# A change to a kernel

A Trainium2 kernel in raw Bass. Each change is traced through the code before it is run; then its result is given, and at the end why.

## The inputs

From the reference program:

~~~python
D_MODEL = 1024
BATCH = 1
SEQ = 256
DEPTH = 1
RET_HEADS = 4
RET_DK = 128
RET_DV = 256
RET_CHUNK = 128
ROPE_BASE = 10000.0
MOBA_HEADS = 8
MOBA_DH = 64
MOBA_BLOCK = 256
MOBA_TOPK = 3
MOBA_QBLOCK = 64
FFN_HIDDEN = ((8 * D_MODEL + 3 * 256 - 1) // (3 * 256)) * 256
RET_QK = RET_HEADS * RET_DK
RET_V = RET_HEADS * RET_DV
MOBA_W = MOBA_HEADS * MOBA_DH
IN_SPLITS = (RET_QK, RET_QK, RET_V, RET_V, MOBA_W, MOBA_W, MOBA_W, D_MODEL, D_MODEL)
IN_COLS = sum(IN_SPLITS)
RMS_EPS = 1e-6
GN_EPS = 1e-5
NEG = -1e30
DEPTH_2 = 2
N_A = DEPTH_2 // 2
N_B = DEPTH_2 - N_A
PLE_DIM = 256
FOX_HEADS = 16
FOX_HEAD_DIM = D_MODEL // FOX_HEADS
FOX_IN = 3 * D_MODEL + FOX_HEADS
FOX_GATE_BIAS = 3.0
MLA_HEADS = 16
QK_NOPE_DIM = 128
QK_ROPE_DIM = 64
V_HEAD_DIM = 128
Q_LORA_RANK = 384
KV_LORA_RANK = 256
ROPE_THETA = 10000.0
D_FF = 2816
BLOCK_Q = 128
LN_EPS = 1e-5
ALPHA = (2 * DEPTH_2) ** 0.25
BETA = (8 * DEPTH_2) ** -0.25
_drawn_inputs = setup_inputs
def setup_inputs(seed=0):
    out = dict(first_inputs(seed))
    for name, value in second_inputs(seed + 1).items():
        if name != "x":
            out[name + "_2"] = value
    return out
def setup_inputs(seed=0):
    import zlib
    import numpy as np
    out = dict(_drawn_inputs(seed))
    spreads = {}
    factors = {'norm1_w': 3.536,
     'q_norm_w': 8.0,
     'k_norm_w': 8.0,
     'norm2_w': 4.273,
     'ple_b_gate_2': 8.0,
     'fox_b_f_2': 44.36,
     'mla_q_norm_2': 8.0,
     'kv_norm_2': 8.0}
    for name, (base, spread) in spreads.items():
        noise = np.random.default_rng([zlib.crc32(name.encode()), seed]).standard_normal(out[name].shape)
        drawn = base * np.exp(spread * noise) if base else spread * noise
        out[name] = __import__('jax').numpy.asarray(drawn.astype(out[name].dtype))
    for name, factor in factors.items():
        out[name] = (out[name] * factor).astype(out[name].dtype)
    return out
~~~

## The kernel

This version passes the check below. Parts that the changes do not touch are left out, as marked.

~~~python
from contextlib import ExitStack
import math
import numpy as np
import concourse.bass as bass
from concourse import mybir
P = 128
T = 2
S = T * P
D = 1024
KD = D // P
CH = 512
RING = 3
UNIT = 2048
F_HID = 2816
HB = 256
FI = F_HID // HB
# ... lines 17 to 29 stand in the diff
ALU = mybir.AluOpType
ACT = mybir.ActivationFunctionType
AX_X = mybir.AxisListType.X
def shape_constants():
    c = {}
    c["ident"] = np.eye(P, dtype=np.float32)
    i = np.arange(P)
# ... lines 37 to 45 left out
    c["decay"] = (dec * RET_DK ** -0.5).reshape(P, RET_H * 3 * P)
    pos = np.arange(S).reshape(T, P).T
    def rope(half, base):
        inv = (base ** (-np.arange(half, dtype=np.float32) / np.float32(half))).astype(np.float32)
        ang = (pos[:, :, None].astype(np.float32) * inv).astype(np.float32)
        return np.cos(ang.astype(np.float64)), np.sin(ang.astype(np.float64))
# ... lines 52 to 60 stand in the diff
    def add(stage, kt, n, halves):
        at.setdefault(stage, []).append(len(units))
        units.append((stage, kt, n, halves))
    def dense(stage, m, k0, kts, c0, n):
        rows = m[k0 * P:(k0 + kts) * P, c0:c0 + n].rearrange("(k p) n -> p k n", p=P)
        a = (kts + 1) // 2
        if kts == 1:
            b = n // 2
            add(stage, kts, n, [((0, 1), (0, b), rows[:, :, 0:b]), ((0, 1), (b, n), rows[:, :, b:n])])
        else:
            add(stage, kts, n, [((0, a), (0, n), rows[:, 0:a, :]), ((a, kts), (0, n), rows[:, a:kts, :])])
    def chunks(stage, m, k, c0, count, n=CH, per=4, first=0):
        for c in range(count):
            for k0 in range(0, k, per):
                dense(f"{stage}{c + first}", m, k0, min(per, k - k0), c0 + c * n, n)
# ... lines 76 to 79 left out
    for name, c0, count in (("rq", 0, 1), ("rk", 512, 1), ("rv", 1024, 2), ("mq", 3072, 1), ("mk", 3584, 1),
                            ("mv", 4096, 1), ("rg", 2048, 2)):
        chunks(name, w_in, KD, c0, count)
    chunks("ga", w_in, KD, 4608, 2)
    chunks("gb", w_in, KD, 5632, 2)
    chunks("ret_out", w["w_ret_out"], KD, 0, 2)
    chunks("moba_out", w["w_moba_out"], 4, 0, 2)
    chunks("w_o", w["w_o"], KD, 0, 2)
# ... lines 88 to 95 stand in the diff
    ffn(2)
    dense("ple_p0", w["ple_w_proj"][0], 0, 2, 0, D)
    chunks("ple_g0", w["ple_w_gate"][0], KD, 0, 2)
    chunks("kv_down", w["kv_w_down"], KD, 0, 1, n=KVL + ROPE_D)
    ffn(3)
    def kv_up(c):
        dense("kv_up", w["kv_w_up"], 0, 2, c * D, D)
    def uq(g):
# ... lines 104 to 123 left out
def build(nc, dram, marks):
    found = {}
    units, unit_at = weight_units(dram)
# ... lines 127 to 132 left out
    with ExitStack() as ctx:
        def sb(name, cols, dt=F32):
            return ctx.enter_context(nc.sbuf_tensor(name, [P, cols], dt))
        sems = {}
        def sem(name):
            sems[name] = ctx.enter_context(nc.semaphore(name))
            return sems[name]
        w_raw = [sb(f"w_raw{s}", UNIT) for s in range(RING)]
        w_hi = [sb(f"w_hi{s}", UNIT, F32R) for s in range(RING)]
# ... lines 142 to 148 stand in the diff
        hTh = sb("hTh", 2 * S, F32R)[:, :].rearrange("p (k n) -> p k n", k=2)
        hTl = sb("hTl", 2 * S, F32R)[:, :].rearrange("p (k n) -> p k n", k=2)
        hLh, hLl = xTh[:, 8:10], xTl[:, 8:10]
        hid = sb("hid", 2 * S)[:, :].rearrange("p (k n) -> p k n", k=2)
        norm_c = hid.rearrange("p k n -> p (k n)")[:, 0:QL]
        tanh = sb("tanh", T * CH)[:, :].rearrange("p (t n) -> p t n", t=T)
        gb = sb("gb", 2 * D)[:, :].rearrange("p (a n) -> p a n", a=2)
# ... lines 156 to 166 left out
        neg_mean, sq_sum, std, rstd = (sb(n, T)[:, :] for n in ("neg_mean", "sq_sum", "std", "rstd"))
        eps = sb("eps", 2)[:, :]
# ... lines 169 to 176 left out
        class Carve:
# ... lines 178 to 183 left out
            def tiles(self, a, n):
                return self(a * n).rearrange("p (a n) -> p a n", a=a)
# ... lines 186 to 201 left out
        mv = c1.tiles(T, 512)
        mo = mqk.rearrange("p (b t) n -> p b t n", b=2)[:, 0]
        rtmp = arena[:, 0:512]
        c1b = carve()
        ro = c1b.tiles(T, D)
        sga = c1b.tiles(T, D)
# ... lines 208 to 214 stand in the diff
        fg = cf.tiles(4, S)[0:FOX_H]
        fo = cf.tiles(T, D)
        fsel_raw = fo.rearrange("p t (h n) -> p (t h) n", n=P)
        cm = carve()
        kT = cm.tiles(MLA_H, S)
        vv = cm.tiles(T, MLA_H * VD)
# ... lines 221 to 231 left out
        bank = [ctx.enter_context(nc.psum_tensor(f"bank{b}", [P, CH], F32))[:, :] for b in range(4)]
        acc_t = ctx.enter_context(nc.psum_tensor("acc", [P, T, D], F32))
        acc = acc_t[:, :, :]
        bank += [acc[:, b // 2, (b % 2) * CH:(b % 2 + 1) * CH] for b in range(4)]
        w_loaded = [sem(f"w_loaded{s}") for s in range(RING)]
        w_hi_done, w_used = sem("w_hi_done"), sem("w_used")
        w_lo_done = [sem(f"w_lo_done{s}") for s in range(RING)]
        pe_done, act_done, dve_done = sem("pe_done"), sem("act_done"), sem("dve_done")
# ... lines 240 to 244 left out
        counts = {"pe_done": 0, "act_done": 0, "dve_done": 0}
# ... lines 246 to 252 left out
        def note(label, name, value):
            assert label not in found, label
            found[label] = (name, value)
        def need(eng, *label):
            if not marks:
                return
            name, value = marks[label]
            if seen.get((eng, name), 0) < value:
                seen[(eng, name)] = value
                ENG[eng].wait_ge(sems[name], value)
# ... lines 263 to 267 left out
        def _(sp):
            def store_x(t):
                sp.dma_start(dram["out"][t * P:(t + 1) * P, :], x[:, t, :]).then_inc(out_stored, 16)
            ENG["sp"] = sp
            def load(u):
                _, kt, n, halves = units[u]
                slot = w_raw[u % RING][:, 0:kt * n].rearrange("p (k n) -> p k n", k=kt)
                if u >= RING:
                    sp.wait_ge(w_lo_done[u % RING], u // RING)
                for (k0, k1), (n0, n1), src in halves:
                    sp.dma_start(slot[:, k0:k1, n0:n1], src).then_inc(w_loaded[u % RING], 16)
            def load_ffn(f):
                u0 = unit_at[f"ffn{f}"][0]
                gate, up, down = ffn_w[f]
                def columns(m, u_slot, need_lo, i):
                    if need_lo is not None:
                        sp.wait_ge(w_lo_done[u_slot], need_lo)
# ... lines 285 to 289 left out
                def down_rows(u_slot, need_lo, i):
                    sp.wait_ge(w_lo_done[u_slot], need_lo)
# ... lines 292 to 317 left out
        def _(pool):
            ENG["pool"] = pool
            pool.memset(eps[:, 0:1], LN_EPS).then_inc(eps_set, 1)
            pool.memset(eps[:, 1:2], RMS_EPS).then_inc(eps_set, 1)
            for u, unit in enumerate(units):
                if unit[0] in POOL_STAGES:
                    cols, slot = unit[1] * unit[2], u % RING
                    pool.wait_ge(w_hi_done, u + 1)
                    pool.tensor_tensor(w_lo[slot][:, 0:cols], w_raw[slot][:, 0:cols],
                                       w_hi[slot][:, 0:cols].bitcast(F32), ALU.subtract).then_inc(w_lo_done[slot], 1)
# ... lines 328 to 333 left out
        for n in ("rope_ret", "rope_mla"):
            const_src[n] = dram[n].rearrange("p (t n) -> p t n", t=T)
        const_src["head_q"] = bcast_rows(dram["q_norm_w"], MOBA_DH)
        const_src["head_k"] = bcast_rows(dram["k_norm_w"], MOBA_DH)
        const_src["fox_b"] = dram["fox_b_f"].rearrange("(h a) -> h a", a=1)
        N_CONST = 16 * len(CONSTS)
# ... lines 340 to 345 stand in the diff
            freed = {b: None for b in range(8)}
            def take(b, label):
                if freed[b]:
                    need("pe", *freed[b])
                freed[b] = label
            def transposes(b, free, label, pairs):
                take(b, free)
                for c, src in pairs:
                    mm = pe.matmul(bank[b][:, c:c + P], src, ident, is_transpose=True, start=True, stop=True)
                mm.then_inc(pe_done, mark("pe_done", *label))
            def mm3(out, ah, al, bh, bl, first, last):
                pe.matmul(out, ah, bh, start=first, stop=False)
                pe.matmul(out, ah, bl, start=False, stop=False)
                return pe.matmul(out, al, bh, start=False, stop=last)
            class Chunk:
# ... lines 361 to 366 left out
                def run(self, *which):
                    last = len(self.us) - 1
                    for t in range(T):
                        if which[0] == 0:
                            take(self.banks[t], ("ev", *self.name, t))
                        for w in which:
                            u, kt = self.us[w], self.kts[w]
                            n = units[u][2]
                            if t == 0:
                                pe.wait_ge(w_lo_done[u % RING], u // RING + 1)
                            wh, wl = (m[u % RING][:, 0:kt * n].rearrange("p (k n) -> p k n", k=kt)
                                      for m in (w_hi, w_lo))
                            cols = slice(0, n) if self.half is None else slice(self.half[1] * CH, (self.half[1] + 1) * CH)
                            for j in range(kt):
# ... lines 381 to 383 left out
                                a, tok = self.slot0 + k, slice(t * P, (t + 1) * P)
                                mm = mm3(bank[self.banks[t]][:, 0:cols.stop - cols.start], self.ah[:, a, tok],
                                         self.al[:, a, tok], wh[:, j, cols], wl[:, j, cols],
                                         w == 0 and j == 0, w == last and j == kt - 1)
                            if t == 0 and w == last:
                                mm.then_inc(pe_done, mark("pe_done", "full", *self.name, 0))
                            if t == 1 and (self.half is None or self.half[1] == 1):
                                mm.then_inc(w_used, 1)
                                if w == last:
                                    note(("full", *self.name, 1), "w_used", u + 1)
                            elif t == 1:
                                mm.then_inc(pe_done, mark("pe_done", "full", *self.name, 1))
            def chunk(stage, banks, src=None, slot0=0, half=None, ready=None):
                c = Chunk(stage, banks, src, slot0, half, ready)
                c.run(*range(len(c.us)))
            def unit_steps(stage, banks, **kw):
                c = Chunk(stage, banks, **kw)
                return [(lambda w=w: c.run(w)) for w in range(len(c.us))]
            def to_xT(site, src, qs_=(0, 1), b0=0, between=None):
                for t in range(T):
                    if t and between:
                        between()
                    for q in qs_:
                        need("pe", *site_ready(site, t, q))
                        transposes(b0 + t * len(qs_) + q - qs_[0], ("xT", site, t, q), ("T", site, t, q),
                                   [(j * P, src[:, t, (4 * q + j) * P:(4 * q + j + 1) * P]) for j in range(4)])
            def need_xT(site, qs_=(0, 1)):
                for t in range(T):
                    for q in qs_:
                        need("pe", "xT", site, t, q)
            def ffn(f, site, mid=None):
# ... lines 415 to 417 left out
                def wide(slot, split, b, ready=False):
                    pe.wait_ge(w_lo_done[slot], split)
                    wh, wl = (w[slot][:, :].rearrange("p (k m n) -> p k m n", k=KD, m=2) for w in (w_hi, w_lo))
                    for m in range(2):
                        for k in range(KD):
# ... lines 423 to 425 left out
                            mm = mm3(bank[b][:, m * S:(m + 1) * S], wh[:, k, m], wl[:, k, m], xTh[:, k], xTl[:, k],
                                     k == 0, k == KD - 1)
                    mm.then_inc(w_used, 1)
                def down(slot, split, hh, hl, first, last, tiles=range(T)):
                    if tiles[0] == 0:
                        pe.wait_ge(w_lo_done[slot], split)
                    wh, wl = (w[slot][:, :].rearrange("p (k n) -> p k n", k=2) for w in (w_hi, w_lo))
                    for t in tiles:
                        tok = slice(t * P, (t + 1) * P)
                        for n in range(2):
                            cols = slice(n * CH, (n + 1) * CH)
                            for k in range(2):
                                mm = mm3(acc[:, t, cols], hh[:, k, tok], hl[:, k, tok], wh[:, k, cols],
                                         wl[:, k, cols], first and k == 0, last and k == 1)
                            if last and (t, n) != (1, 1):
                                mm.then_inc(pe_done, mark("pe_done", "ffn_full", f, t, n))
                    if tiles[-1] == T - 1:
                        mm.then_inc(w_used, 1)
# ... lines 444 to 468 left out
            def attention(name, heads, qk, v, dv, fill):
                def scores(h):
                    take(4 + h % 2, ("exp", name, h))
                    b = bank[4 + h % 2]
                    for t in range(T):
                        c0 = t * P
# ... lines 475 to 482 stand in the diff
                def turn(h):
                    need("pe", "exp", name, h)
                    transposes(6, ("pT", name, h), ("PT", name, h),
                               [(c * P, pr[:, h % 2, c * P:(c + 1) * P]) for c in range(3)])
                def weigh(h):
                    take(7, ("o", name, h))
# ... lines 489 to 503 left out
            def tok(t):
                return slice(t * P, (t + 1) * P)
            def pair(h):
                return slice(64 * (h % 2), 64 * (h % 2) + 64)
# ... lines 508 to 568 left out
            for l in range(2):
# ... lines 570 to 573 left out
                def turn_ckv():
                    for t in range(T):
                        need("pe", "ckv", t)
                        take(2 + t, ("ckvT", t))
                        for c in range(3):
                            src = cq[:, t, c * P:(c + 1) * P] if c < 2 else kr[:, t, :]
                            mm = pe.matmul(bank[2 + t][:, c * P:(c + 1) * P], src, ident, is_transpose=True,
                                           start=True, stop=True)
                        mm.then_inc(pe_done, mark("pe_done", "ckvTf", t))
                ffn(1 + 2 * l, ("raw", 5)[l], turn_ckv if l else None)
                def kv(c):
                    u = unit_at["kv_up"][c]
                    pe.wait_ge(w_lo_done[u % RING], u // RING + 1)
                    wh, wl = (w[u % RING][:, :].rearrange("p (k h a n) -> p k h a n", k=2, h=4, a=2)
# ... lines 588 to 590 left out
                    for i in range(2):
                        take(i, ("kT", c, i))
                        for h in range(2):
                            for k in range(2):
                                mm = mm3(bank[i][:, h * S:(h + 1) * S], wh[:, k, 2 * i + h, 0], wl[:, k, 2 * i + h, 0],
                                         cTh[:, k], cTl[:, k], k == 0, k == 1)
                        mm.then_inc(pe_done, mark("pe_done", "kTf", c, i))
                    for t in range(T):
                        take(2 + t, ("vv", c, t))
                        for k in range(2):
                            mm = mm3(bank[2 + t].rearrange("p (h n) -> p h n", h=4), cTh[:, k, tok(t)],
                                     cTl[:, k, tok(t)], wh[:, k, :, 1], wl[:, k, :, 1], k == 0, k == 1)
                        if t == 0:
                            mm.then_inc(pe_done, mark("pe_done", "vf", c, 0))
                    mm.then_inc(w_used, 1)
# ... lines 606 to 608 left out
                else:
                    to_xT(6, x, b0=4, between=lambda: kv(0))
                if l == 0:
                    need_xT(2)
                    u = unit_at["fox_f"][0]
                    take(4, ("fz",))
# ... lines 615 to 662 stand in the diff
                                   [(j * P, fo[:, t, (4 + j) * P:(5 + j) * P]) for j in range(4)])
                    need_xT("fox", (1,))
                    o0[1]()
                    o1[1]()
                else:
# ... lines 668 to 671 left out
                    for t in range(T):
                        need("pe", "cqn", t)
                        take(6 + t, ("cqT", t))
                        for c in range(3):
                            mm = pe.matmul(bank[6 + t][:, c * P:(c + 1) * P], cq[:, t, c * P:(c + 1) * P], ident,
                                           is_transpose=True, start=True, stop=True)
                        mm.then_inc(pe_done, mark("pe_done", "cqTf", t))
# ... lines 679 to 684 left out
                    def uq(g):
                        u = unit_at["uq"][g]
                        pe.wait_ge(w_lo_done[u % RING], u // RING + 1)
                        wh, wl = (w[u % RING][:, 0:3 * QL].rearrange("p (k n) -> p k n", k=3) for w in (w_hi, w_lo))
                        for t in range(T):
                            take(t, ("qs", g, t))
                            for j in range(3):
                                mm = mm3(bank[t][:, 0:QL], cTh[:, j, tok(t)], cTl[:, j, tok(t)], wh[:, j],
                                         wl[:, j], j == 0, j == 2)
                            if t == 0:
                                mm.then_inc(pe_done, mark("pe_done", "qf", g, 0))
                        mm.then_inc(w_used, 1)
# ... lines 697 to 707 left out
                    def mla_qk(h, t):
                        g, keys = h // 2, slice(0, (t + 1) * P)
# ... lines 710 to 715 left out
                    fill = {s: [] for s in range(MLA_H + 2)}
# ... lines 717 to 747 left out
        def _(act):
            ENG["act"] = act
            for name, dst in CONSTS:
                act.dma_start(dst, const_src[name]).then_inc(const_loaded, 16)
            split = [0]
            def split_to(n):
                while split[0] < min(n, N_UNITS):
                    u = split[0]
                    cols = units[u][1] * units[u][2] or UNIT
                    act.wait_ge(w_loaded[u % RING], 32 * (u // RING + 1))
                    if u >= RING:
                        act.wait_ge(w_used, u - RING + 1)
                    nc.scalar.activation(w_hi[u % RING][:, 0:cols], w_raw[u % RING][:, 0:cols], ACT.Copy)\
                        .then_inc(w_hi_done, 1)
                    split[0] += 1
            def ahead(stage, part=None):
                us = unit_at[stage]
                split_to((us[-1] if part is None else us[part]) + RING)
            def go(label, out, in_, func=ACT.Copy, **kw):
                nc.scalar.activation(out, in_, func, **kw).then_inc(act_done, mark("act_done", *label))
            def xT_evac(site, qs_=(0, 1), slot0=0, b0=0, scale=1.0, tiles=range(T)):
                for t in tiles:
                    for q in qs_:
                        need("act", "T", site, t, q)
                        b = b0 + t * len(qs_) + q - qs_[0]
                        go(("xTh", site, t, q), xTh[:, slot0 + 4 * q:slot0 + 4 * q + 4, t * P:(t + 1) * P],
                           bank[b].rearrange("p (k n) -> p k n", k=4), scale=scale)
            def load_norm(site):
# ... lines 776 to 778 left out
                act.dma_start(gb[:, 0, :], bcast_rows(g, D)).then_inc(gb_loaded, 16)
                act.dma_start(gb[:, 1, :], bcast_rows(b if b is not None else g, D)).then_inc(gb_loaded, 16)
            def spread(site, t, rms=False):
                need("act", *(("sum", site, t) if rms else ("mean", site, t)))
                go((), squares, x[:, t], ACT.Square, bias=0.0 if rms else neg_mean[:, t:t + 1],
                   accum_out=sq_sum[:, t:t + 1])
                act.wait_ge(act_done, counts["act_done"])
# ... lines 786 to 797 stand in the diff
                u0 = unit_at[f"ffn{f}"][0]
                g0 = f * FI
                def split_unit(slot, loaded, used):
                    act.wait_ge(w_loaded[slot], loaded)
                    act.wait_ge(w_used, used)
                    nc.scalar.activation(w_hi[slot][:, :], w_raw[slot][:, :], ACT.Copy).then_inc(w_hi_done, 1)
                def half_tanh(i, used):
                    act.wait_ge(w_used, used)
                    nc.scalar.activation(tanh[:, 0], bank[0], ACT.Tanh, scale=0.5).then_inc(tanh_done, 1)
                def hT_round(i, used, dst):
                    act.wait_ge(hid_done, i + (g0 + 1))
                    if used is not None:
                        act.wait_ge(w_used, used)
                    nc.scalar.activation(dst, hid, ACT.Copy).then_inc(hT_hi, 1)
# ... lines 812 to 834 left out
            def attention(name, heads, scale, fill):
                def exps(h):
                    need("act", "soft", name, h)
                    s = 2 * (h % 4)
                    b = bank[4 + h % 2]
                    for t in range(T):
                        c = slice(0, P) if t == 0 else slice(P, 3 * P)
                        go(("exp", name, h) if t else (), pr[:, h % 2, c], b[:, c], ACT.Exp,
                           bias=negmax[:, s + t:s + t + 1], scale=scale, accum_out=psum_e[:, s + t:s + t + 1])
                def turned(h):
                    need("act", "PT", name, h)
                    go(("pT", name, h), pT[:, h % 2], bank[6][:, 0:3 * P])
                for s in range(heads + 3):
                    for work in fill.get(s - 1, ()):
                        work()
                    if s < heads:
                        exps(s)
                    if 1 <= s <= heads:
                        turned(s - 1)
            def copy_chunk(stage, banks, dst):
                for t in range(T):
                    need("act", "full", stage, t)
                    go(("ev", stage, t), dst(t), bank[banks[t]])
# ... lines 858 to 877 left out
            for n, stage in enumerate(("mq0", "mk0")):
                ahead(stage)
                for t in range(T):
                    need("act", "full", stage, t)
                    go(("ev", stage, t), mqk[:, 2 * n + t], bank[2 * n + t])
                    act.wait_ge(act_done, counts["act_done"])
# ... lines 884 to 910 left out
            def keep_gate(n, c):
                stage, dst = f"{n}{c}", {"ga": sga, "gb": sgb}[n]
# ... lines 913 to 926 left out
            xT_evac("mix", slot0=8, scale=0.5)
            ahead("w_o0")
            ahead("w_o1")
            norm_and_turn(1, rms=True)
            load_norm(2)
            ffn(0)
# ... lines 933 to 939 stand in the diff
                    for t in range(T):
                        need("act", "full", "kv_down0", t)
                        go(("kvsq", t), tanh[:, t, 0:KVL], bank[4 + t][:, 0:KVL], ACT.Square,
                           accum_out=stats[:, t:t + 1])
                def keep_ckv():
# ... lines 945 to 950 left out
                def keep_kv(c):
# ... lines 952 to 956 left out
                    for t in range(T):
                        need("act", "vf", c, t)
                        go(("vv", c, t), vv[:, t, 4 * c * VD:4 * (c + 1) * VD], bank[2 + t])
                if l == 0:
                    norm_and_turn(2, then=lambda t, n=split[0] + 1: split_to(n))
                else:
                    norm_and_turn(6, then=lambda t, n=split[0] + 1: keep_kv(0) if t else split_to(n), b0=4)
# ... lines 964 to 970 stand in the diff
                    act.wait_ge(act_done, counts["act_done"])
# ... lines 972 to 1011 stand in the diff
                    act.dma_start(norm_c[:, 0:QL], bcast_rows(dram["q_norm"], QL)).then_inc(aux_loaded, 16)
                    keep_kv(1)
                    ahead("dq0")
                    for t in range(T):
                        need("act", "full", "dq0", t)
                        go(("cqsq", t), tanh[:, t, 0:QL], bank[4 + t][:, 0:QL], ACT.Square,
# ... lines 1018 to 1044 left out
                    fill = {s: [] for s in range(MLA_H + 2)}
# ... lines 1046 to 1061 left out
                act.dma_start(pb, bcast_rows(dram["ple_b"][l], D)).then_inc(aux_loaded, 16)
# ... lines 1063 to 1077 left out
                if l == 0:
                    load_norm(6)
                    act.dma_start(norm_c[:, 0:KVL], bcast_rows(dram["kv_norm"], KVL)).then_inc(aux_loaded, 16)
        @block.vector
        def _(dve):
            ENG["dve"] = dve
            split = [0]
            def split_to(n):
                while split[0] < min(n, N_UNITS):
                    u = split[0]
                    if units[u][0] not in POOL_STAGES:
                        dve.wait_ge(w_hi_done, u + 1)
                        lo(u % RING, units[u][1] * units[u][2] or UNIT)
                    split[0] += 1
            def lo(slot, cols=UNIT):
                nc.vector.tensor_tensor(w_lo[slot][:, 0:cols], w_raw[slot][:, 0:cols],
                                        w_hi[slot][:, 0:cols].bitcast(F32), ALU.subtract)\
                    .then_inc(w_lo_done[slot], 1)
            def ahead(stage, part=None):
                us = unit_at[stage]
                split_to((us[-1] if part is None else us[part]) + RING)
            def did(ins, *label):
                ins.then_inc(dve_done, mark("dve_done", *label))
            def settle():
                dve.wait_ge(dve_done, counts["dve_done"])
# ... lines 1103 to 1117 left out
            def xT_evac(site, qs_=(0, 1), slot0=0, b0=0, scale=None, tiles=range(T), whole=False):
                for t in tiles:
                    for q in qs_:
                        need("dve", "xTh", site, t, q)
                        b = b0 + t * len(qs_) + q - qs_[0]
                        if whole:
                            b = b0
                        sl = (slice(None), slice(slot0 + 4 * q, slot0 + 4 * q + 4), slice(t * P, (t + 1) * P))
                        src = bank[b].rearrange("p (k n) -> p k n", k=4)
                        if scale is None:
                            did(nc.vector.tensor_tensor(xTl[sl], src, xTh[sl].bitcast(F32), ALU.subtract),
                                "xT", site, t, q)
                        else:
                            did(nc.vector.scalar_tensor_tensor(out=xTl[sl], in0=src, scalar=scale,
                                                               in1=xTh[sl].bitcast(F32), op0=ALU.mult,
                                                               op1=ALU.subtract), "xT", site, t, q)
# ... lines 1134 to 1138 left out
            def norm_and_turn(site, finish, rms=False, b0=0):
                tmp = pp if site in (5, 9) else None
                def mean(t):
# ... lines 1142 to 1149 left out
                    if t == 0:
                        dve.wait_ge(gb_loaded, 32 * (site + 1))
# ... lines 1152 to 1157 left out
                def inverse(t):
                    need("dve", "std", site, t)
                    did(nc.vector.reciprocal(rstd[:, t:t + 1], std[:, t:t + 1]))
                    if rms and t == 0:
                        dve.wait_ge(gb_loaded, 32 * (site + 1))
                    settle()
                def apply(t, q):
                    cols = slice(q * CH, (q + 1) * CH)
                    if rms:
                        did(nc.vector.scalar_tensor_tensor(out=normed[:, t, cols], in0=x[:, t, cols],
                                                           scalar=rstd[:, t:t + 1], in1=gb[:, 0, cols],
                                                           op0=ALU.mult, op1=ALU.mult), "norm", site, t, q)
                    else:
                        did(nc.vector.scalar_tensor_tensor(out=x[:, t, cols], in0=part(t, q), scalar=rstd[:, t:t + 1],
                                                           in1=gb[:, 1, cols], op0=ALU.mult, op1=ALU.add),
                            "norm", site, t, q)
                def rest(t, q):
                    if site < 9:
                        xT_evac(site, (q,), b0=b0 + 2 * t + q, tiles=(t,), whole=True)
                finish(0)
                mean(0)
                inverse(0)
                apply(0, 0)
# ... lines 1181 to 1191 stand in the diff
                u0 = unit_at[f"ffn{f}"][0]
                g0 = f * FI
                half = 0.5 if f == 0 else 0.25
                def hidden(i):
                    dve.wait_ge(tanh_done, i + (g0 + 1))
                    nc.vector.scalar_tensor_tensor(out=hid, in0=halves(tanh[:, 0]), scalar=1.0, in1=halves(bank[0]),
                                                   op0=ALU.add, op1=ALU.mult).then_inc(hid_part, 1)
                def hidden_up(i, used):
                    dve.wait_ge(w_used, used)
# ... lines 1201 to 1241 left out
            def attention(name, heads, out, dv, fill):
                def soft(h):
                    need("dve", "S", name, h)
                    if h >= 4:
                        need("dve", "exp", name, h - 4)
                    s, a = 2 * (h % 4), 4 * (h % 2)
                    b = bank[4 + h % 2]
                    did(nc.vector.tensor_reduce(rs_a[:, a:a + 1], b[:, 0:P], AX_X, ALU.max))
                    did(nc.vector.tensor_reduce(rs_a[:, a + 1:a + 2], b[:, P:3 * P], AX_X, ALU.max))
                    settle()
                    did(nc.vector.tensor_scalar(negmax[:, s:s + 2], rs_a[:, a:a + 2], -SCALE[name], None, ALU.mult),
                        "soft", name, h)
                def gather(h):
                    need("dve", "PV", name, h)
                    s, r = 2 * (h % 4), 2 * (h % 2)
                    did(nc.vector.reciprocal(rsum[:, r:r + 2], psum_e[:, s:s + 2]))
                    settle()
                    for t in range(T):
                        did(nc.vector.tensor_scalar(out(h, t), bank[7][:, t * dv:(t + 1) * dv],
                                                    rsum[:, r + t:r + t + 1], None, ALU.mult),
                            *(("o", name, h) if t else ()))
                for s in range(heads + 3):
                    for work in fill.get(s - 1, ()):
                        work()
                    if s < heads:
                        soft(s)
                    if 2 <= s < heads + 2:
                        gather(s - 2)
# ... lines 1270 to 1393 left out
            for l in range(2):
# ... lines 1395 to 1426 left out
                if l == 0:
                    ahead("fox_f")
                    need("dve", "fox_f")
                    did(nc.vector.tensor_scalar(fg[:, 0], bank[4][0:FOX_H, 0:S], fox_b, None, ALU.add), "fz")
                    need("dve", "fexp")
                    did(nc.vector.tensor_scalar(fg[:, 3], fg[:, 2], 1.0, None, ALU.add), "fexp1")
                    did(nc.vector.tensor_scalar(fg[:, 0], fg[:, 0], 0.0, None, ALU.min))
# ... lines 1434 to 1453 stand in the diff
                else:
                    ahead("dq0")
                    for t in range(T):
                        need("dve", "cqsq", t)
                    did(nc.vector.tensor_scalar(rs_v[:, 0:T], stats[:, 0:T], 1.0 / QL, RMS_EPS, ALU.mult, ALU.add))
# ... lines 1459 to 1493 left out
                    fill = {s: [] for s in range(MLA_H + 2)}
# ... lines 1495 to 1535 left out
def kernel(**inputs):
# ... lines 1537 to 1555 left out
    def program(marks):
        nc = bacc.Bacc("TRN2", target_bir_lowering=False, num_devices=1)
        dram = {n[3:]: nc.dram_tensor(n, v.shape, mybir.dt.from_np(v.dtype), kind="ExternalInput").ap()
                for n, v in arrays.items()}
        dram["out"] = nc.dram_tensor("out_x", (S, D), F32, kind="ExternalOutput").ap()
# ... lines 1561 to 1566 left out
~~~

## The check

Each version is built for the chip and then run in the instruction-level simulator with its race detector on. The run must end, and the outputs must be finite and agree with the reference within bounds. A version can fail by a data race, a semaphore race, a deadlock, NaN or inf, wrong values, a read of memory that it has not written, or a refusal by the build. The simulator fills memory that was never written with NaN and refuses most reads of bytes that still belong to an earlier tile.

## Change 1, to the kernel above

~~~diff
--- before.py
+++ after.py
@@ -17,13 +17,15 @@
 RET_H, RET_DK, RET_DV = 4, 128, 256
 MOBA_H, MOBA_DH = 8, 64
 FOX_H, FOX_DH = 16, 64
+FOX_LO = 32
+FOX_K = FOX_LO + FOX_H
 MLA_H, NOPE, ROPE_D, VD = 16, 128, 64, 128
 QL, KVL = 384, 256
 PLE = 256
 RMS_EPS, LN_EPS, GN_EPS = 1e-6, 1e-5, 1e-5
 ALPHA = float((2 * 2) ** 0.25)
 NEG = -1e30
-POOL_STAGES = ("kv_up", "fox_in1", "fox_in3", "fox_in5", "uq", "mla_oa0", "mla_oa1")
+POOL_STAGES = ("kv_up", "fox_q1", "fox_k1", "fox_q2", "fox_k2", "fox_v5", "fox_q3", "fox_k3", "uq", "mla_oa0", "mla_oa1")
 F32 = mybir.dt.float32
 F32R = mybir.dt.float32r
 I32 = mybir.dt.int32
@@ -52,9 +54,10 @@
     for name, half in (("rope_ret", RET_DK // 2), ("rope_mla", ROPE_D // 2)):
         cos, sin = rope(half, np.float32(10000.0))
         c[name] = np.concatenate([cos, cos, -sin, sin], 2).reshape(P, T * 4 * half)
-    sel = np.zeros((FOX_H, FOX_H, P))
-    sel[np.arange(FOX_H), np.arange(FOX_H), :] = -math.sqrt(FOX_DH)
-    c["sel"] = sel.reshape(FOX_H, FOX_H * P)
+    sel = np.zeros((FOX_K, FOX_H, P))
+    for r in (0, FOX_LO):
+        sel[r + np.arange(FOX_H), np.arange(FOX_H), :] = -math.sqrt(FOX_DH)
+    c["sel"] = sel.reshape(FOX_K, FOX_H * P)
     return {n: np.ascontiguousarray(a, dtype=np.float32) for n, a in c.items()}
 def weight_units(w):
     units, at = [], {}
@@ -88,8 +91,15 @@
     ffn(0)
     ffn(1)
     dense("fox_f", w["fox_w_in"], 0, KD, 3 * D, FOX_H)
-    for c in (0, 2, 4, 1, 3, 5):
-        chunks("fox_in", w["fox_w_in"], KD, c * CH, 1, first=c)
+    def fox_qk(j):
+        for c0, name in ((0, "q"), (D, "k")):
+            dense(f"fox_{name}{j}", w["fox_w_in"], 0, KD, c0 + j * S, S)
+    fox_qk(0)
+    chunks("fox_v", w["fox_w_in"], KD, 4 * CH, 1, first=4)
+    fox_qk(1)
+    fox_qk(2)
+    chunks("fox_v", w["fox_w_in"], KD, 5 * CH, 1, first=5)
+    fox_qk(3)
     for k0 in (0, 4):
         for c in range(2):
             dense(f"fox_o{c}", w["fox_w_o"], k0, 4, c * CH, CH)
@@ -142,7 +152,7 @@
         w_lo = [sb(f"w_lo{s}", UNIT, F32R) for s in range(RING)]
         x = sb("x", T * D)[:, :].rearrange("p (t n) -> p t n", t=T)
         xTh = sb("xTh", 16 * S, F32R)[:, :].rearrange("p (k n) -> p k n", k=16)
-        fsel = xTh[0:FOX_H, 8:16, :].rearrange("p k (a n) -> p (k a) n", n=P)
+        fsel = xTh[0:FOX_K, 8:16, :].rearrange("p k (a n) -> p (k a) n", n=P)
         xTl = sb("xTl", 16 * S, F32R)[:, :].rearrange("p (k n) -> p k n", k=16)
         cTh = sb("cTh", 3 * S, F32R)[:, :].rearrange("p (k n) -> p k n", k=3)
         cTl = sb("cTl", 3 * S, F32R)[:, :].rearrange("p (k n) -> p k n", k=3)
@@ -208,7 +218,6 @@
         sgb = c1b.tiles(T, D)
         normed = c1b.tiles(T, D)
         cf = carve()
-        fqk = cf.tiles(T, 512)
         fqT = cf.tiles(8, S)
         fkT = cf.tiles(8, S)
         fv = cf.tiles(T, D)
@@ -340,6 +349,8 @@
         def site_ready(site, t, q):
             return {"ret": ("ev", f"rg{q}", t), "moba": ("o", "moba", MOBA_H - 1), "mix": ("ev", f"moba_out{q}", t),
                     "fox": ("o", "fox", 8 * q + 7), "raw": ("ffn_out", 0, t)}.get(site, ("norm", site, t, q))
+        FOX_FILL = {0: ("fox_q1", 0), 2: ("fox_k1", 1), 3: ("fox_q2", 2), 4: ("fox_k2", 3), 8: ("fox_q3", 2),
+                    9: ("fox_k3", 3)}
         @block.tensor
         def _(pe):
             ENG["pe"] = pe
@@ -475,8 +486,8 @@
                         out = b[:, c0:c0 + (t + 1) * P]
                         pe.matmul(out, ident_r, mask_r[:, P - c0:], start=True, stop=False)
                         *more, (q, k, _) = qk(h, t)
-                        for a, b_, o in more:
-                            pe.matmul(out if o is None else b[:, c0 + o * P:c0 + (o + 1) * P], a, b_,
+                        for a, b_, n in more:
+                            pe.matmul(out if n is None else out.rearrange("p (a n) -> p a n", a=n), a, b_,
                                       start=False, stop=False)
                         mm = pe.matmul(out, q, k, start=False, stop=True)
                     mm.then_inc(pe_done, mark("pe_done", "S", name, h))
@@ -615,48 +626,44 @@
                     pe.wait_ge(w_lo_done[u % RING], u // RING + 1)
                     wh, wl = (w[u % RING][:, 0:KD * FOX_H].rearrange("p (k n) -> p k n", k=KD) for w in (w_hi, w_lo))
                     for k in range(KD):
+                        for t in range(T):
+                            need("pe", "xT", 2, t, k // 4)
                         mm = mm3(bank[4][0:FOX_H, 0:S], wh[:, k], wl[:, k], xTh[:, k], xTl[:, k], k == 0, k == KD - 1)
                     mm.then_inc(w_used, 1)
                     note(("fox_f",), "w_used", u + 1)
-                    chunk("fox_in0", (0, 1))
-                    chunk("fox_in2", (2, 3))
-                    def turn_fox(c, b):
-                        for t in range(T):
-                            need("pe", "ev", f"fox_in{c}", t)
-                            transposes(b + t, ("fT", c, t), ("fTf", c, t),
-                                       [(j * P, fqk[:, t, j * P:(j + 1) * P]) for j in range(4)])
-                    turn_fox(0, 4)
-                    fox_4 = unit_steps("fox_in4", (0, 1))
-                    fox_4[0]()
-                    turn_fox(2, 6)
-                    fox_4[1]()
-                    for c in (0, 2):
-                        for t in range(T):
-                            need("pe", "fT", c, t)
+                    def turned(stage, b):
+                        u = unit_at[stage][0]
+                        take(b, ("fT", stage))
+                        pe.wait_ge(w_lo_done[u % RING], u // RING + 1)
+                        wh, wl = (w[u % RING][:, :].rearrange("p (k m n) -> p k m n", k=KD, m=2) for w in (w_hi, w_lo))
+                        for m in range(2):
+                            for k in range(KD):
+                                mm = mm3(bank[b][:, m * S:(m + 1) * S], wh[:, k, m], wl[:, k, m], xTh[:, k],
+                                         xTl[:, k], k == 0, k == KD - 1)
+                        mm.then_inc(w_used, 1)
+                        note(("full", stage), "w_used", u + 1)
+                    turned("fox_q0", 0)
+                    turned("fox_k0", 1)
+                    chunk("fox_v4", (2, 3))
                     need("pe", "cum")
-                    need("pe", "ev", "fox_in4", 1)
                     need("pe", "fsel")
                     def fox_qk(h, t):
-                        keys = slice(0, (t + 1) * P)
-                        out = []
-                        for c in (cTh, cTl):
-                            out.append((fsel[:, h, :], c[0:FOX_H, 0, keys], None))
-                        for c in (cTh, cTl):
-                            for o in range(t + 1):
-                                out.append((c[0:FOX_H, 1, tok(t)], fsel[:, h, :], o))
-                        out.append((fqT[pair(h), h // 2, tok(t)], fkT[pair(h), h // 2, keys], None))
-                        return out
-                    def ready_b(c):
-                        for t in range(T):
-                            need("pe", "fT", c, t)
-                    f1, f3, f5 = (unit_steps(f"fox_in{c}", b) for c, b in ((1, (2, 3)), (3, (0, 1)), (5, (2, 3))))
+                        need("pe", "fT", f"fox_q{h // 4}")
+                        need("pe", "fT", f"fox_k{h // 4}")
+                        keys, n = slice(0, (t + 1) * P), t + 1
+                        rows = fsel[:, h, :].unsqueeze(1).broadcast_to([FOX_K, n, P])
+                        return [(fsel[:, h, :], cTh[0:FOX_K, 0, keys], None),
+                                (cTh[0:FOX_K, 1, tok(t)], rows, n),
+                                (fqT[pair(h), h // 2, tok(t)], fkT[pair(h), h // 2, keys], None)]
+                    def fox_v(h, t):
+                        need("pe", "ev", f"fox_v{4 + h // 8}", 1)
+                        return fv[:, t, h * FOX_DH:(h + 1) * FOX_DH]
+                    v5 = unit_steps("fox_v5", (0, 1))
                     o0, o1 = (unit_steps(f"fox_o{c}", b) for c, b in ((0, (0, 1)), (1, (2, 3))))
-                    attention("fox", FOX_H, fox_qk, lambda h, t: fv[:, t, h * FOX_DH:(h + 1) * FOX_DH], FOX_DH,
-                              {0: [f1[0]], 1: [f1[1]], 2: [f3[0]], 3: [lambda: turn_fox(1, 2), f3[1]], 4: [f5[0]],
-                               5: [lambda: turn_fox(3, 0), f5[1]],
-                               7: [lambda: ready_b(1), lambda: ready_b(3), lambda: need("pe", "ev", "fox_in5", 1)],
-                               11: [lambda: to_xT("fox", fo, (0,), b0=2)],
-                               13: [lambda: need_xT("fox", (0,)), o0[0]], 15: [o1[0]]})
+                    fill = {s: [lambda a=a: turned(*a)] for s, a in FOX_FILL.items()}
+                    fill |= {5: [v5[0]], 6: [v5[1]], 11: [lambda: to_xT("fox", fo, (0,), b0=2)],
+                             13: [lambda: need_xT("fox", (0,)), o0[0]], 15: [o1[0]]}
+                    attention("fox", FOX_H, fox_qk, fox_v, FOX_DH, fill)
                     for t in range(T):
                         need("pe", *site_ready("fox", t, 1))
                         transposes(4 + t, ("xT", "fox", t, 1), ("T", "fox", t, 1),
@@ -786,12 +793,17 @@
                 e = 1 if rms else 0
                 go(("std", site, t), std[:, t:t + 1], sq_sum[:, t:t + 1], ACT.Sqrt, bias=eps[:, e:e + 1], scale=1.0 / D)
             def norm_and_turn(site, rms=False, then=None, b0=0):
+                go((), std[:, 0:1], eps[:, 0:1], ACT.Sqrt)
+                act.wait_ge(act_done, counts["act_done"])
                 for t in range(T):
                     spread(site, t, rms)
+                for t in range(T):
+                    if t and site < 9:
+                        xT_evac(site, b0=b0, tiles=(0,))
                     if then is not None:
                         then(t)
-                    if site < 9:
-                        xT_evac(site, b0=b0, tiles=(t,))
+                if site < 9:
+                    xT_evac(site, b0=b0, tiles=(1,))
             def load_p(l):
                 act.dma_start(pin, dram["p"][l].rearrange("(t p) n -> p t n", p=P)).then_inc(p_loaded, 16)
             def ffn(f, mid=None):
@@ -933,7 +945,7 @@
             for l in range(2):
                 if l == 0:
                     xT_evac("raw")
-                    act.dma_start(fsel_raw[0:FOX_H], dram["sel"].rearrange("p (h n) -> p h n", h=FOX_H))\
+                    act.dma_start(fsel_raw[0:FOX_K], dram["sel"].rearrange("p (h n) -> p h n", h=FOX_H))\
                         .then_inc(aux_loaded, 16)
                 if l == 1:
                     ahead("kv_down0")
@@ -964,7 +976,7 @@
                 load_norm(3 + 4 * l)
                 if l == 0:
                     act.wait_ge(aux_loaded, 16)
-                    go(("fsel",), fsel, fsel_raw[0:FOX_H])
+                    go(("fsel",), fsel, fsel_raw[0:FOX_K])
                     ahead("fox_f")
                     need("act", "fz")
                     go(("fabs",), fg[:, 1], fg[:, 0], ACT.Abs)
@@ -972,40 +984,29 @@
                     go(("fexp",), fg[:, 2], fg[:, 1], ACT.Exp, scale=-1.0)
                     need("act", "fexp1")
                     go(("fln",), fg[:, 3], fg[:, 3], ACT.Ln)
-                    ahead("fox_in0")
-                    def keep_fqk(c, b):
-                        for t in range(T):
-                            need("act", "full", f"fox_in{c}", t)
-                            if c:
-                                need("act", "fTf", {2: 0, 1: 2, 3: 1}[c], t)
-                            go(("ev", f"fox_in{c}", t), fqk[:, t], bank[b + t])
-                    def keep_fT(c, b):
-                        for t in range(T):
-                            need("act", "fTf", c, t)
-                            dst = (fqT, fkT)[c // 2][:, 4 * (c % 2):4 * (c % 2) + 4, t * P:(t + 1) * P]
-                            go(("fT", c, t), dst, bank[b + t].rearrange("p (k n) -> p k n", k=4))
+                    def keep_turned(stage, b):
+                        ahead(stage)
+                        need("act", "full", stage)
+                        j = 2 * int(stage[-1])
+                        go(("fT", stage), (fqT, fkT)[stage[4] == "k"][:, j:j + 2, :],
+                           bank[b].rearrange("p (k n) -> p k n", k=2))
                     def keep_fv(c, b):
-                        copy_chunk(f"fox_in{c}", (b, b + 1), lambda t: fv[:, t, (c - 4) * CH:(c - 3) * CH])
-                    ahead("fox_in0")
-                    keep_fqk(0, 0)
-                    ahead("fox_in2")
+                        ahead(f"fox_v{c}")
+                        copy_chunk(f"fox_v{c}", (b, b + 1), lambda t: fv[:, t, (c - 4) * CH:(c - 3) * CH])
+                    keep_turned("fox_q0", 0)
+                    keep_turned("fox_k0", 1)
+                    go((), cTh[0:FOX_K, 0:2, :], x[0:FOX_K, 0, 0:2 * S].rearrange("p (a n) -> p a n", a=2), scale=0.0)
                     need("act", "cumf")
+                    act.wait_ge(act_done, counts["act_done"])
                     go(("cumh",), cTh[0:FOX_H, 0, :], fg[:, 1])
                     go(("ncumh",), cTh[0:FOX_H, 1, :], fg[:, 1], scale=-1.0)
-                    keep_fT(0, 4)
-                    keep_fqk(2, 2)
-                    ahead("fox_in4")
-                    keep_fT(2, 6)
-                    keep_fv(4, 0)
-                    base = unit_at["fox_in1"][0]
-                    attention("fox", FOX_H, FOX_DH ** -0.5,
-                              {0: [lambda: split_to(base + 4)], 1: [lambda: split_to(base + 5), lambda: keep_fqk(1, 2)],
-                               2: [lambda: split_to(base + 6)],
-                               3: [lambda: split_to(base + 7), lambda: keep_fT(1, 2), lambda: keep_fqk(3, 0)],
-                               4: [lambda: split_to(base + 8)],
-                               5: [lambda: split_to(base + 9), lambda: keep_fT(3, 0), lambda: keep_fv(5, 2)],
-                               11: [lambda: xT_evac("fox", (0,), b0=2)], 13: [lambda: split_to(base + 10)],
-                               15: [lambda: split_to(base + 11)]})
+                    keep_fv(4, 2)
+                    u5, uo = unit_at["fox_v5"][0], unit_at["fox_o0"][0]
+                    fill = {s: [lambda a=a: keep_turned(*a)] for s, a in FOX_FILL.items()}
+                    fill |= {5: [lambda: split_to(u5 + RING)], 6: [lambda: keep_fv(5, 0)],
+                             11: [lambda: xT_evac("fox", (0,), b0=2)], 13: [lambda: split_to(uo + 3)],
+                             15: [lambda: split_to(uo + 4)]}
+                    attention("fox", FOX_H, FOX_DH ** -0.5, fill)
                     xT_evac("fox", (1,), b0=4)
                     ahead("fox_o1")
                 else:
@@ -1181,11 +1182,11 @@
                 apply(0, 1)
                 finish(1)
                 mean(1)
-                rest(0, 0)
                 inverse(1)
                 apply(1, 0)
+                apply(1, 1)
+                rest(0, 0)
                 rest(0, 1)
-                apply(1, 1)
                 rest(1, 0)
                 rest(1, 1)
             def ffn(f, alpha, mid=None):
@@ -1434,20 +1435,21 @@
                     settle()
                     need("dve", "fln")
                     did(nc.vector.tensor_tensor_scan(fg[:, 1], fg[:, 0], fg[:, 3], 0.0, ALU.add, ALU.subtract), "cumf")
-                    ahead("fox_in0")
-                    ahead("fox_in2")
+                    ahead("fox_q0")
+                    ahead("fox_k0")
                     need("dve", "ncumh")
-                    did(nc.vector.tensor_tensor(cTl[0:FOX_H, 0, :], fg[:, 1], cTh[0:FOX_H, 0, :].bitcast(F32),
+                    lo_rows = slice(FOX_LO, FOX_K)
+                    did(nc.vector.tensor_tensor(cTh[lo_rows, 0, :], fg[:, 1], cTh[0:FOX_H, 0, :].bitcast(F32),
                                                 ALU.subtract))
-                    did(nc.vector.scalar_tensor_tensor(out=cTl[0:FOX_H, 1, :], in0=fg[:, 1], scalar=-1.0,
+                    did(nc.vector.scalar_tensor_tensor(out=cTh[lo_rows, 1, :], in0=fg[:, 1], scalar=-1.0,
                                                        in1=cTh[0:FOX_H, 1, :].bitcast(F32), op0=ALU.mult,
                                                        op1=ALU.subtract), "cum")
-                    ahead("fox_in4")
-                    base = unit_at["fox_in1"][0]
+                    ahead("fox_v4")
+                    uo = unit_at["fox_o0"][0]
                     attention("fox", FOX_H, lambda h, t: fo[:, t, h * FOX_DH:(h + 1) * FOX_DH], FOX_DH,
-                              {4: [lambda: split_to(base + 8)], 6: [lambda: split_to(base + 9)],
-                               12: [lambda: xT_evac("fox", (0,), b0=2)], 13: [lambda: split_to(base + 10)],
-                               15: [lambda: split_to(base + 11)]})
+                              {10: [lambda: split_to(uo + 1)], 11: [lambda: split_to(uo + 2)],
+                               12: [lambda: xT_evac("fox", (0,), b0=2)], 13: [lambda: split_to(uo + 3)],
+                               15: [lambda: split_to(uo + 4)]})
                     xT_evac("fox", (1,), b0=4)
                     ahead("fox_o1")
                     finish = update("fox_o", ALPHA)
~~~

### Trace

Step 1. Hunks in order.
- Constants: FOX_LO=32, FOX_K=48; POOL_STAGES gets the new names.
- sel grows to 48 rows, filled at 0..15 and 32..47.
- weight_units: fox_in chunks become fox_q0..3 and fox_k0..3 (8x256) and fox_v4, fox_v5.
- fsel covers partitions 0:48; fqk leaves the cf carve.
- FOX_FILL gives turn and bank.
- scores: the third tuple item becomes a repeat count.
- PE fox: `turned` writes q and k transposed; the bias product has K=48.
- ACT norm_and_turn: an early Sqrt, both spreads first, evacuations later.
- ACT fox: 48-row sel, keep_turned, zeroing of cTh, new fill.
- DVE: norm order, low parts into cTh[32:48], new fill.

Step 2. Does the ring stay aligned? The old list had six chunks of two units, 12 in all. The new one has q0,k0,v4a,v4b,q1,k1,q2,k2,v5a,v5b,q3,k3, also 12, each 8*256 or 4*512 = 2048 columns. Later slots keep their numbers. Source columns are j*256, 1024+j*256, 2048 and 2560, which cover Q, K and V.

Step 3. Is the consumption order the unit order, as w_used requires? PE runs fox_f, q0, k0, v4a, v4b, then by fill key 0:q1, 2:k1, 3:q2, 4:k2, 5:v5a, 6:v5b, 8:q3, 9:k3, 13:o0a, 15:o1a, then o0b, o1b. The dense loop over `for k0 in (0, 4)` lists o0a,o1a,o0b,o1b. The orders agree, so `note(("full", stage), "w_used", u + 1)` names the right count.

Step 4. First trips as a deadlock question. Let q0=b. ACT `ahead("fox_q0")` splits to b+2, needing w_used>=b, met by fox_f. `ahead("fox_k0")` splits b+3 (v4b), needing q0 used. DVE blocks in its own ahead("fox_k0") for that w_hi, but it already made lo for q0 and k0 in ahead("fox_f"), and cumf precedes it. PE can use q0, ACT proceeds, DVE resumes. ACT then meets `need("act", "cumf")`, already issued. ncumh releases DVE, whose cum releases PE. keep_fv(4) splits q1 and k1, needing v4a used; Pool makes their lo. No cycle.

Step 5. Middle and last trips. Key 3: ahead(q2) splits v5a, needing k1 used, done at key 2. Key 5: `split_to(u5 + RING)` reaches q3, needing k2 used. Key 6 reaches k3, needing v5a used. Key 8 splits uo, needing v5b used. Key 9 splits uo+1. DVE keys 10 and 11 make lo for uo and uo+1, before PE key 13. Key 13 splits uo+2 (k3 used), key 15 uo+3 (o0a used). All are met by earlier keys. DVE skips Pool units by name, so each unit has one lo producer.

Step 6. Are heads ready in time? scores(4) needs q1,k1, kept by ACT before exps(1) and exps(3). scores(8) needs q2,k2, kept before exps(4) and exps(5). scores(12) needs q3,k3, kept before exps(10). The PE loop's fill placement is left out, but either side of scores(s) meets these. weigh(8) needs ev fox_v5, kept before exps(7).

Step 7. PSUM banks. Bank 0: q0, q1, v5 t0, o0. Bank 1: k0, k1, v5 t1, o0 t1. Bank 2: v4 t0, q2, q3, fox transpose, o1 t0. Bank 3: v4 t1, k2, k3, transpose, o1 t1. Each passes through `take`, whose previous label is fT or ev, marked by the evacuating copy. Attention keeps banks 4..7. In turned, m=0 finishes before m=1 starts, so clearing the bank's bits, as the Trainium skill's PSUM page describes, loses nothing.

Step 8. Layout. wh[:, k, m] is [128,128], xTh[:, k] is [128,256], the output is features by tokens. `stage[4] == "k"` indexes "fox_k0" correctly; j=2*int selects slots 2j' and 2j'+1. Head 5 reads slot 2, partitions 64..127, inside q1. Correct.

Step 9. Could the K=48 product meet NaN in rows 16..31? sel has zeros there and all 48 rows are loaded and copied. cTh rows 0..47, slots 0 and 1, are set by `scale=0.0` over x[0:48,0,0:512], finite and normalised; T for site 2, already awaited, follows those writes. `act.wait_ge(act_done, counts["act_done"])` orders the zeroing before rows 0..15. DVE writes 32..47 after need ncumh, a later act_done value. Every row is written.

Step 10. Operands. DVE inputs fg[:,1] and cTh[0:16] both start in quadrant 0, so the two-input hazard of the VectorE page does not arise; the output starts at 32, a quadrant start, with 16 rows. In bias terms, the first product gives -8*(hi+lo) per key, the second -8*(-c) per query repeated n times. For t=1, out is [128,256], seen as [128,2,128], matching rows [48,2,128]. A zero step in the moving operand is a plain access pattern. MLA's third tuple item is in lines left out.

Step 11. Arena. If both carves start alike, fo moves from 8192..10239 to 7168..9215 and meets the second half of normed (6144..8191). Does the sel DMA overwrite a live normed? It is issued after `xT_evac("raw")`, so after PE finished ffn(0), whose input transposes read normed. Closed. Later, gather writes fo only after PV, which follows fsel. The places of pin and pp are left out.

Step 12. xTh slots 0..3 are overwritten at key 11, while q3 and k3 read the old contents. T fox follows k3 in PE order, and matmuls complete in program order, so the evacuation is ordered. Slots 8..15 hold fsel only after ffn(1).

Step 13. Norm reorder. ACT: early Sqrt, spread(0), spread(1), then(0), evac 0, then(1), evac 1. DVE: mean(0), inverse(0), both applies, finish(1), mean(1), inverse(1), applies, rests. spread(1) needs mean(1), before any rest; no cycle. At site 6, PE's kv(0) follows the first transposes, and its split comes before then(0), at the end of ACT's ffn(3), needing no evacuation. keep_kv(0) still precedes evac 1, and PE runs kv(0) before the second transposes.

Step 14. The early Sqrt writes std[:,0:1] before need mean. Does DVE still read the old std? A prior site's T, already awaited by ACT, follows norm, which follows that reciprocal. The following wait orders spread's own std write. spread shows no eps_set wait, so the wait must stand in left-out lines; its place before the first norm is not visible. The buffer behind squares is also unseen, and spread(1) may now overlap the first PE transposes; DVE already read those banks beside it before.

Step 15. Weighing. No visible fault follows. The riskiest new access is the 48-row read of cTh, closed by the zeroing and its act_done wait. Residual doubt lies in squares, eps, arena tails and the broadcast operand. The forecast is that the version passes.

Verdict before the run: it passes the check (chance of passing: 82 in 100).

### Result

The version failed with a data race.

~~~text
PsumBankConflict: PSUM bank conflict (core 0): PE WRITE(acc) and the earlier PE WRITE(acc) both use PSUM bank 5, partitions 0-31, and nothing orders them: the earlier instruction is PE instruction #3967 and engine PE is only synchronized with PE instructions through #3860. PSUM collision: two Tensor Engine matmuls from different row tiles (stationary operands at SBUF partitions 0 and 64, tiling mode 64x128) write the same PSUM bank quadrant (partitions 0-127 and 0-127) without ordering. The PE array runs different row tiles of one tiling mode concurrently; on trn2 this is NRT error 1004 (PSUM_COLLISION) at 4 or more fp32 columns per matmul and silently wrong sums at 1-2 columns.
Prior Instruction I-3168 :  PE Matmult out=[dt.float32@acc_set+512:[[2048, 128], [1, 128]]] in=[dt.float32r@xTh_set+2176:[[4096, 48], [1, 128]], dt.float32r@cTh_set+256:[[768, 48], [1, 128]]] start_tensor_calc=False stop_tensor_calc=False tile_size=(64, 128) tile_position=(0, 0) 
Current Instruction I-3169 :  PE Matmult out=[dt.float32@acc_set+512:[[2048, 128], [1, 128]]] in=[dt.float32@arena_set+871936:[[13568, 64], [1, 128]], dt.float32@arena_set+869888:[[13568, 64], [1, 128]]] start_tensor_calc=False stop_tensor_calc=True tile_size=(64, 128) tile_position=(64, 0) 
~~~

## Trying a fix

Both instructions write bank 5 (`acc` offset 512), the score bank of odd heads. I-3168 reads 48 rows of `xTh` at 2176, which is slot 8 plus 128, so `fsel[:, 1, :]`, and `cTh` at 256: the repeated bias product of head 1, t=0. I-3169 is its q-k product, on partitions 64..127 by `pair(1)`. Raising the bias depth from 16 to `FOX_K` = 48 put it in mode 64x128 at row 0, the same mode as q-k at row 64. Every odd head does this for both t. The repair must take the bias out of that mode. `FOX_LO` = 64 makes `FOX_K` = 80, above 64, so both bias products use all row tiles, as the mask product does. Reordering alone would still leave an odd head's bias and q-k products in one mode, on different row tiles, in one bank with nothing ordering them.

~~~diff
--- before.py
+++ after.py
@@ -18,5 +18,5 @@
 MOBA_H, MOBA_DH = 8, 64
 FOX_H, FOX_DH = 16, 64
-FOX_LO = 32
+FOX_LO = 64
 FOX_K = FOX_LO + FOX_H
 MLA_H, NOPE, ROPE_D, VD = 16, 128, 64, 128
~~~

With 80 rows only q-k remains in mode 64x128, and each head keeps one row tile there. The constant also moves sel, its load, the zeroing and the low parts: rows 16..63 stay zero, and DVE writes 64..79 from a quadrant start. Every buffer already spans 128 partitions, so no column is added. The wider rows follow the same waits. The remaining risk is a later fault, such as the reordered norms at later sites, hidden behind this stop. Chance of passing: 85 in 100.

The patched version passed the check.

The pass shows that the bias and q-k products no longer meet as two row tiles of one mode, in the simulator; the patched version was not run on a chip. The fault is cured with no order added. The folded bias product stays, with 32 more zero rows to load and clear. No later fault appeared behind this one. The word "must" in the try is too strong: a semaphore wait on PE for the completion of the earlier of the two writes would also have met the rule.

## Why change 1 failed

The rule that decides the case is in the message and on the Trainium skill's PSUM page: different row tiles of one tiling mode may not write one bank and quadrant unordered. Before the change the 16-row bias products likely took a 32-row tile, hence another mode. The fault is real on trn2: that page measured error 1004 at 4 or more fp32 columns, and each of these writes at least 128.

The trace in hindsight. Step 10 fell short. It took up the operands of the K=48 product and said "A zero step in the moving operand is a plain access pattern", checking values and shapes but not which rows of the PE array each stationary operand occupies. Step 7 closed the banks with "Each passes through `take`" and "Attention keeps banks 4..7". `take` orders reuse of a bank against its evacuation and says nothing about successive matmuls within one score. Step 7's "whose previous label is fT or ev" is also too narrow: `to_xT("fox", fo, (0,), b0=2)` leaves `xT` labels on banks 2 and 3 before `o1` takes them, though the wait in `take` covers those labels too.

Step 12 says "matmuls complete in program order", which is enough for the evacuation it judges. It does not make two row tiles safe in one bank.

The printed code sufficed: `FOX_K = FOX_LO + FOX_H` gives 48, above 32 and within 64, and `pair(h)` starts at 64 for odd heads, as Step 8 worked out for head 5. Step 15 ranked the 48-row read as riskiest, but only for unwritten rows. Its "No visible fault follows" is false, and so is its forecast of a pass.

To carry over. When a change alters the contraction rows of a matmul that writes to a bank with others, work out the row tile of each neighbour, from start partition and row count for every head parity. Two different row tiles of one tiling mode into one bank and quadrant need ordering beyond program order.
